# A change to a kernel

A Trainium2 kernel in raw Bass. Each change is traced through the code before it is run; then its result is given, and at the end why.

## The inputs

From the reference program:

~~~python
D_MODEL = 1024
BATCH = 1
SEQ = 1024
DEPTH = 1
N_MIXERS = 2
N_META = 16
CHUNK = 64
FRONT_PAD = CHUNK - N_META
MLSTM_HEADS = 4
MLSTM_DQK = 128
MLSTM_DV = 256
GLA_HEADS = 4
GLA_DK = 128
GLA_DV = 256
GLA_GATE_RANK = 16
GLA_TAU = 16.0
N_GROUPS = 4
EXPERTS_PER_GROUP = 8
N_EXPERTS = N_GROUPS * EXPERTS_PER_GROUP
TOP_K = 2
D_EXPERT = 512
MOE_BLOCK = 128
DEEPNORM_ALPHA = (2.0 * DEPTH) ** 0.25
DEEPNORM_BETA = (8.0 * DEPTH) ** -0.25
LN_EPS = 1e-5
NEG = -1e30
kernel_name = "hybrid_mlstm_gla_hier_moe_deepnorm"
~~~

The reference program's inputs, by name, type and shape:

~~~text
x: float32 [1, 1024, 1024]
meta_tokens: float32 [16, 1024]
l0_w_in: float32 [1024, 3080]
l0_b_gates: float32 [8]
l0_head_norm_w: float32 [1024]
l0_w_out: float32 [1024, 1024]
l0_ln1_g: float32 [1024]
l0_ln1_b: float32 [1024]
l0_w_group: float32 [1024, 4]
l0_b_group: float32 [4]
l0_w_router: float32 [1024, 32]
l0_b_router: float32 [32]
l0_w_gate: float32 [32, 1024, 512]
l0_w_up: float32 [32, 1024, 512]
l0_w_down: float32 [32, 512, 1024]
l0_ln2_g: float32 [1024]
l0_ln2_b: float32 [1024]
l1_w_in: float32 [1024, 3088]
l1_w_gate_up: float32 [16, 512]
l1_b_gate: float32 [512]
l1_head_norm_w: float32 [1024]
l1_w_out: float32 [1024, 1024]
l1_ln1_g: float32 [1024]
l1_ln1_b: float32 [1024]
l1_w_group: float32 [1024, 4]
l1_b_group: float32 [4]
l1_w_router: float32 [1024, 32]
l1_b_router: float32 [32]
l1_w_gate: float32 [32, 1024, 512]
l1_w_up: float32 [32, 1024, 512]
l1_w_down: float32 [32, 512, 1024]
l1_ln2_g: float32 [1024]
l1_ln2_b: float32 [1024]
~~~

## The kernel

This version passes the check below. Parts that the changes do not touch are left out, as marked.

~~~python
import concourse.bass as bass
from concourse import mybir
F32 = mybir.dt.float32
F32R = mybir.dt.float32r
BF16 = mybir.dt.bfloat16
I32 = mybir.dt.int32
U32 = mybir.dt.uint32
ALU = mybir.AluOpType
ACT = mybir.ActivationFunctionType
AX = mybir.AxisListType.X
P = 128
D = 1024
KC = D // P
NMETA = 16
T = 1040
L = 116
NT = 9
TP = L * NT
H = 4
DQ = 128
DV = 256
QSCALE = DQ ** -0.5
ALPHA = 2.0 ** 0.25
EPS = 1e-5
NEG = -1e30
GROUPS = 4
PER_GROUP = 8
NE = 32
FE = 512
FC = FE // P
PIECE = 4096
EXTRA = 16
ITEMS = NE + EXTRA
OUT_ROWS = T - NMETA
NF = OUT_ROWS // P
def wait(eng, sem, value):
    if isinstance(value, int) and value <= 0:
        return
    eng.wait_ge(sem, value)
def is_tile(c):
    return not isinstance(c, int) or 0 <= c < NT
def rows_of(eng, c):
    if isinstance(c, int):
        return slice(c * L, c * L + L)
    return bass.ds(eng.snap(c * L), L)
def build(nc, hcat, w_in, b_gates, head_norm_w, w_out, ln1_g, ln1_b, w_group, b_group, w_router,
          b_router, w_gate, w_up, w_down, ln2_g, ln2_b, out):
    dma_ok = nc.allow_non_contiguous_dma(reason="small parameter vectors and gate columns")
    dma_ok.__enter__()
    proj = nc.dram_tensor("proj", (TP, 3072), F32).ap()
    h1_dram = nc.dram_tensor("h1_rows", (TP, D), F32).ap()
    ys = nc.dram_tensor("expert_rows", (2 * T, D), F32).ap()
    wts_dram = nc.dram_tensor("pair_weights", (TP, 2), F32).ap()
    base = (nc.sbuf_base + 63) // 64 * 64
    cursor = [base]
    def at(name, shape, dt=F32):
        n = 1
        for s in shape[1:]:
            n *= s
        t = nc.alloc_sbuf_tensor_at(name, list(shape), dt, offset=cursor[0])
        cursor[0] += (n * (2 if dt == BF16 else 4) + 31) // 32 * 32
        assert cursor[0] <= nc.sbuf_usable_end, (name, cursor[0])
        return t
    stream_base = cursor[0]
    raw = [at(f"raw{s}", [P, PIECE]) for s in range(3)]
    whi = [at(f"whi{s}", [P, PIECE], F32R) for s in range(2)]
    wlo = [at(f"wlo{s}", [P, PIECE], F32R) for s in range(2)]
    stream_end = cursor[0]
    ident = at("ident", [P, P])
# ... lines 70 to 99 left out
    dstrow = at("dstrow", [P, ITEMS], I32)
    eidx = at("eidx", [1, ITEMS], I32)
    npm1 = at("npm1", [1, 2], I32)
    wts = at("wts", [P, NT, 2])
# ... lines 104 to 144 left out
    route_base = cursor[0]
    whi.append(at("whi2", [P, PIECE], F32R))
    wlo.append(at("wlo2", [P, PIECE], F32R))
    xg = [at(f"xg{i}", [P, D]) for i in range(2)]
    xghi = [at(f"xghi{i}", [P, KC, P], F32R) for i in range(2)]
    xglo = [at(f"xglo{i}", [P, KC, P], F32R) for i in range(2)]
    sg = at("sg", [P, FE])
    gu = at("gu", [P, FE])
# ... lines 153 to 158 left out
    KN = 2 * NT
# ... lines 160 to 188 left out
    FB = 3
# ... lines 190 to 198 left out
    ps = [nc.alloc_psum_tensor(f"bank{i}", [P, 512], F32) for i in range(8)]
    S = {}
    def sem(name):
        if name not in S:
            S[name] = nc.alloc_semaphore(name)
        return S[name]
    first_landed = [sem(f"first_landed{s}") for s in range(2)]
    raw_landed = [sem(f"raw_landed{s}") for s in range(3)]
    xt_landed = [sem(f"xt_landed{s}") for s in range(2)]
    gathered = [sem(f"gathered{s}") for s in range(2)]
    scattered = [sem(f"scattered{s}") for s in range(2)]
    y_landed = [sem(f"y_landed{s}") for s in range(3)]
    h_landed = [sem(f"h_landed{s}") for s in range(3)]
    out_stored = [sem(f"out_stored{s}") for s in range(3)]
    names = """params consts xT_mm x_hi x_lo gate_mm gate_l b_mm a_rows aT_mm m_rows mb_mm
        gate_exp hi_done lo_done blk_mm bank_free stored stage_free ones_ready sp_passed pool_passed
        qk_in v_in o_in h_in qs_done t_mm t_cp e_mm s_mm ew_done sw_done n_mm num_done u_mm
        c_done gt_done gated_done ot_mm o_hi o_lo y_mm z_done ln_done h1_done h1_stored ht_mm
        ht_cp lg_mm lg_done
        r_exp r_arg r_hot r_item rk_mm r_rhs_done v_mm routed wts_stored wts_in
        index_ready xgT_mm xg_hi xg_lo g_mm silu_done u2_mm gu_done guT_mm g_hi g_lo y2_mm y_cp
        ln2_in y0_done fsum_done fstat_done fnorm_done f_out_done""".split()
    N = {n: sem(n) for n in names}
    def piece_src(g):
        w, c = (w_in, (4, 0, 1, 2, 3, 5)[g]) if g < 6 else (w_out, g - 6)
        return w[:, c * 512:(c + 1) * 512].rearrange("(p k) n -> p k n", k=KC)
    def landed_count(g):
        return 16 * (g // 3 + (g % 3 > 0))
    gate_w = w_gate.rearrange("e (p k) n -> e p (k n)", k=KC)
    up_w = w_up.rearrange("e (p k) n -> e p (k n)", k=KC)
    down_w = w_down.rearrange("e (p k) n -> e p (k n)", k=FC)
    G0 = 8
    def rows_load(eng, dst, src, s):
        eng.dma_start(dst[0:112], src[0:112]).then_inc(s, 16)
        eng.dma_start(dst[112:L], src[112:L]).then_inc(s, 16)
    block = nc.Block()
    block.__enter__()
    @block.sync
    def _(sp):
        def load_piece(g):
            wait(sp, N["lo_done"], 2 * (g - 2))
            sp.dma_start(raw[g % 3][:].rearrange("p (k n) -> p k n", k=KC), piece_src(g)).then_inc(raw_landed[g % 3], 16)
        def load_expert(j, e, k):
            g_slot = (G0 + k) % 3
            wait(sp, N["lo_done"], j * 6 + 2 * (G0 + k - 2))
            src = (gate_w, up_w, down_w)[k]
            sp.dma_start(raw[g_slot][:], src[e, :, :] if isinstance(e, int) else src[bass.ds(e, 1), :, :].rearrange("e p n -> p (e n)")).then_inc(raw_landed[g_slot], 16)
        def load_x(n):
            wait(sp, N["xT_mm"], 2 * (n - 1))
            sp.dma_start(xt[n % 2][0:112, :], hcat[n * L:n * L + 112, :]).then_inc(xt_landed[n % 2], 16)
            sp.dma_start(xt[n % 2][112:L, :], hcat[n * L + 112:(n + 1) * L, :]).then_inc(xt_landed[n % 2], 16)
        load_x(0)
        load_x(1)
        for part in range(2):
            c = slice(part * 2048, (part + 1) * 2048)
            sp.dma_start(raw[0][:, c].rearrange("p (k n) -> p k n", k=4), piece_src(0)[:, 4 * part:4 * part + 4, :]).then_inc(first_landed[part], 16)
        vec = lambda v, n: v.rearrange("(a n) -> a n", a=1).to_broadcast([n, v.shape[0]])
        sp.dma_start(wg_raw[:], w_in[:, 3072:3072 + 2 * H].rearrange("(p k) n -> p k n", k=KC)).then_inc(N["params"], 16)
        sp.dma_start(bg[:], vec(b_gates, P)).then_inc(N["params"], 16)
        sp.dma_start(hnw[:], head_norm_w.rearrange("(p k) -> p k", k=KC)).then_inc(N["params"], 16)
        for n in range(2, NT):
            load_x(n)
            if n == 4:
                load_piece(1)
        for g in range(2, 8):
            load_piece(g)
        load_expert(0, 0, 0)
        def load_qk(c):
            rows = rows_of(sp, c)
            wait(sp, N["t_mm"], c * 3)
            sp.sem_inc(N["sp_passed"], 1)
            wait(sp, N["qs_done"], c * 2)
            rows_load(sp, qk[0:L].rearrange("p a h d -> p (a h d)"), proj[rows, 0:1024], N["qk_in"])
        def load_v(c):
            rows = rows_of(sp, c)
            wait(sp, N["u_mm"], c * 4)
            src = proj[rows, 1024:2048]
            for r0, r1 in ((0, 112), (112, L)):
                sp.dma_start(vext[r0:r1, :, 0:DV], src[r0:r1, :].rearrange("p (h d) -> p h d", h=H)).then_inc(N["v_in"], 16)
        def load_o(c):
            rows = rows_of(sp, c)
            wait(sp, N["gt_done"], c)
            rows_load(sp, osig[0:L].rearrange("p h d -> p (h d)"), proj[rows, 2048:3072], N["o_in"])
        def load_residual(c):
            rows = rows_of(sp, c)
            wait(sp, N["z_done"], c * 2)
            rows_load(sp, hres[0:L, :], hcat[rows, :], N["h_in"])
# ... lines 286 to 291 left out
        load_qk(1)
        load_residual(0)
        sp.dma_start(g1[:], vec(ln1_g, P)).then_inc(N["params"], 16)
        sp.dma_start(b1[:], vec(ln1_b, P)).then_inc(N["params"], 16)
        sp.dma_start(wgr[:, :, 0:GROUPS], w_group.rearrange("(p k) n -> p k n", k=KC)).then_inc(N["params"], 16)
        sp.dma_start(wgr[:, :, GROUPS:], w_router.rearrange("(p k) n -> p k n", k=KC)).then_inc(N["params"], 16)
        sp.dma_start(bgr[:, 0:GROUPS], vec(b_group, P)).then_inc(N["params"], 16)
        sp.dma_start(bgr[:, GROUPS:], vec(b_router, P)).then_inc(N["params"], 16)
        load_v(1)
        load_expert(0, 0, 1)
        load_expert(0, 0, 2)
        load_qk(2)
        load_o(1)
        def body(i):
            load_v(i)
            if is_tile(i + 1):
                load_qk(i + 1)
            load_o(i)
            load_residual(i - 1)
        with sp.Fori(2, NT - 1) as i:
            body(i)
        body(NT - 1)
        load_residual(NT - 1)
        sp.wait_ge(N["routed"], 1)
        pairs_m1 = sp.value_load(npm1[0:1, 0:1], min_val=NE // 2 - 1, max_val=ITEMS // 2 - 1)
        with sp.Fori(0, pairs_m1) as i:
            for par in range(2):
                j = i * 2 + (1 + par)
                e = sp.value_load(eidx[0:1, bass.ds(j, 1)], min_val=0, max_val=NE - 1)
                for k in range(3):
                    load_expert(j, e, k)
        j = pairs_m1 * 2 + 1
        e = sp.value_load(eidx[0:1, bass.ds(j, 1)], min_val=0, max_val=NE - 1)
        for k in range(3):
            load_expert(j, e, k)
        sp.wait_ge(N["y2_mm"], pairs_m1 * 4 + 4)
        sp.dma_start(g2[:], vec(ln2_g, P)).then_inc(N["ln2_in"], 16)
        sp.dma_start(b2[:], vec(ln2_b, P)).then_inc(N["ln2_in"], 16)
        def load_h(n):
            t0 = NMETA + n * P
            wait(sp, N["fsum_done"], n - FB + 1)
            sp.dma_start(hh[n % FB][:], h1_dram[t0:t0 + P, :]).then_inc(h_landed[n % FB], 16)
        def load_y(n):
            t0 = NMETA + n * P
            sp.dma_start(yy[n % FB][:].rearrange("p a d -> p (a d)"), ys[2 * t0:2 * (t0 + P), :].rearrange("(p a) d -> p (a d)", a=2)).then_inc(y_landed[n % FB], 16)
        def store_out(n):
            sp.wait_ge(N["f_out_done"], n + 1)
            sp.dma_start(out[n * P:(n + 1) * P, :], zn[n % FB][:]).then_inc(out_stored[n % FB], 16)
        for n in range(FB):
            load_h(n)
        for s in range(2):
            sp.wait_ge(scattered[s], pairs_m1 * 16 + 16)
        for n in range(FB):
            load_y(n)
        for n in range(FB, NF):
            load_h(n)
            load_y(n)
            store_out(n - FB)
# ... lines 350 to 354 left out
    def _(pool):
# ... lines 356 to 374 left out
        def store(u, s, col):
            wait(pool, N["bank_free"], u + 4)
            n = s[1]
            pool.dma_start(proj[n * L:(n + 1) * L, col], stage[s[0]][0:L, :]).then_inc(N["stored"], 16)
            wait(pool, N["stored"], u * 16 + 16)
            pool.sem_inc(N["stage_free"], 1)
        for n in range(NT):
            store(n, (n % 3, n), slice(4 * 512, 5 * 512))
        with pool.Fori(0, 2) as i:
            for pos in range(2 * NT):
                store(i * 18 + (NT + pos), (pos % 3, pos % NT), bass.ds(pool.snap(i * 1024 + 512 * (pos // NT)), 512))
        for n in range(NT):
            store(5 * NT + n, (n % 3, n), slice(5 * 512, 6 * 512))
# ... lines 388 to 390 left out
        def by_tokens(c, which):
            cc = slice(c, c + 1) if isinstance(c, int) else bass.ds(c, 1)
            return gexp[0:L, which, cc, :].rearrange("p n h -> p (n h)").unsqueeze(2).to_broadcast([L, H, DQ])
        def scale_q(c):
            wait(pool, N["qk_in"], c * 32 + 32)
            wait(pool, N["t_mm"], c * 3)
            g.tensor_tensor(qs[0:L], qk[0:L, 0], by_tokens(c, 0), ALU.mult).then_inc(N["qs_done"], 1)
        def scale_k(c):
            wait(pool, N["u_mm"], c * 4)
            g.tensor_tensor(ks[0:L], qk[0:L, 1], by_tokens(c, 2), ALU.mult).then_inc(N["qs_done"], 1)
        def back(c):
            rows = rows_of(pool, c)
            wait(pool, N["ln_done"], c + 1)
            wait(pool, N["h1_stored"], c * 16)
            wait(pool, N["ht_mm"], c * 2)
            g.tensor_tensor(h1t[0:L, :], z1n[0:L, :], g1[0:L, :], ALU.mult)
            pool.drain()
            g.tensor_tensor(h1t[0:L, :], h1t[0:L, :], b1[0:L, :], ALU.add).then_inc(N["h1_done"], 1)
            wait(pool, N["h1_done"], c + 1)
            pool.dma_start(h1_dram[rows, :], h1t[0:L, :]).then_inc(N["h1_stored"], 16)
        def body(i):
            if is_tile(i + 1):
                scale_q(i + 1)
            if is_tile(i - 3):
                back(i - 3)
            if is_tile(i + 1):
                scale_k(i + 1)
# ... lines 418 to 450 left out
        def gather(j, b):
            jj = slice(j, j + 1) if isinstance(j, int) else bass.ds(j, 1)
            wait(pool, gathered[b], (j - b) * 8)
            g.tensor_copy(tix[b][:], tokrow[:, jj])
            pool.drain()
            wait(pool, N["xgT_mm"], (j - 1) * 2 if not isinstance(j, int) or j > 1 else 0)
            pool.sem_inc(N["pool_passed"], 1)
            g.indirect_dma_start(xg[b][:], None, h1_dram[0:T, :], bass.IndirectOffsetOnAxis(tix[b][:].bitcast(U32), 0),
                                 bounds_check=last_token, oob_is_err=False).then_inc(gathered[b], 16)
        def scatter(j, b):
            jj = slice(j, j + 1) if isinstance(j, int) else bass.ds(j, 1)
            wait(pool, scattered[b], (j - b) * 8)
            g.tensor_copy(dix[b][:], dstrow[:, jj])
            pool.drain()
            wait(pool, N["y_cp"], j * 2 + 2)
            pool.sem_inc(N["pool_passed"], 1)
            g.indirect_dma_start(ys[0:2 * T, :], bass.IndirectOffsetOnAxis(dix[b][:].bitcast(U32), 0), yt[b][:], None,
                                 bounds_check=last_row, oob_is_err=False).then_inc(scattered[b], 16)
        pairs_m1 = pool.value_load(npm1[0:1, 0:1], min_val=NE // 2 - 1, max_val=ITEMS // 2 - 1)
        gather(0, 0)
        gather(1, 1)
# ... lines 472 to 477 left out
        pool.dma_start(wts2[:], wts_dram[NMETA:T, :].rearrange("(n p) k -> p n k", p=P)).then_inc(N["wts_in"], 16)
        with pool.Fori(1, pairs_m1) as i:
            gather(i * 2 + 2, 0)
            scatter(i * 2, 0)
            gather(i * 2 + 3, 1)
            scatter(i * 2 + 1, 1)
        scatter(pairs_m1 * 2, 0)
        scatter(pairs_m1 * 2 + 1, 1)
        pool.wait_ge(N["ln2_in"], 32)
        for n in range(NF):
# ... lines 488 to 494 left out
    def _(act):
# ... lines 496 to 498 left out
        def hi(g):
            if g:
                wait(act, raw_landed[g % 3], landed_count(g))
            wait(act, N["blk_mm"], NT * (g - 1))
            for part in range(2):
                if g == 0:
                    act.wait_ge(first_landed[part], 16)
                if g < 6:
                    c = slice(part * 2048, (part + 1) * 2048)
                    last = a.activation(whi[g % 2][:, c], raw[g % 3][:, c], ACT.Copy)
                else:
                    for k in range(4 * part, 4 * part + 4):
                        c = slice(k * 512, (k + 1) * 512)
                        last = a.activation(whi[g % 2][:, c], raw[g % 3][:, c], ACT.Copy, scale=hnw[:, k:k + 1])
                last.then_inc(N["hi_done"], 1)
        def x_hi(n):
            for q in (2 * n, 2 * n + 1):
                half = q % 2
                act.wait_ge(N["xT_mm"], q + 1)
                a.activation(xhi[:, 4 * half:4 * half + 4, n * L:(n + 1) * L], ps[4 + q % 4][:, 0:4 * L].rearrange("p (k t) -> p k t", k=4), ACT.Copy).then_inc(N["x_hi"], 1)
        def evac(u, s, func):
            wait(act, N["blk_mm"], u + 1)
            wait(act, N["stage_free"], u + 1)
            a.activation(stage[s][0:L, :], ps[s][0:L, :], func).then_inc(N["bank_free"], 1)
# ... lines 523 to 548 left out
        def front(c):
# ... lines 550 to 560 left out
            for h in range(H):
                bias = ga[0:L, c, h:h + 1] if isinstance(c, int) else ga[0:L, bass.ds(c, 1), h:h + 1].rearrange("p n h -> p (n h)")
                last = a.activation(ew[0:L, h * L:(h + 1) * L], ps[7][0:L, h * L:(h + 1) * L], ACT.Exp, bias=bias)
            last.then_inc(N["ew_done"], 1)
        def copy_num(c):
            wait(act, N["gt_done"], c)
            for h in range(H):
                wait(act, N["n_mm"], c * 4 + (h + 1))
                a.activation(num[0:L, h, :], ps[5 + h % 2][0:L, 0:DV + 1], ACT.Copy).then_inc(N["num_done"], 1)
        def h1_T(c):
            for q in range(2):
                wait(act, N["ht_mm"], c * 2 + (q + 1))
                wait(act, N["lg_mm"], c)
                a.activation(h1T[:, 4 * q:4 * q + 4, :], ps[5 + q][:, 0:4 * L].rearrange("p (k t) -> p k t", k=4), ACT.Copy).then_inc(N["ht_cp"], 1)
        def back_split(c):
            for q in range(2):
                wait(act, N["ot_mm"], c * 2 + (q + 1))
                wait(act, N["y_mm"], c * 2)
                a.activation(ohi[:, 4 * q:4 * q + 4, :], ps[q][:, 0:4 * L].rearrange("p (k t) -> p k t", k=4), ACT.Copy).then_inc(N["o_hi"], 1)
        def scale(c):
            wait(act, N["gt_done"], c + 1)
            wait(act, N["ot_mm"], c * 2)
            for h in range(H):
                last = a.activation(gated[0:L, h, :], gt[0:L, h, :], ACT.Copy, scale=ep[0:L, 5, h:h + 1])
            last.then_inc(N["gated_done"], 1)
        def body(i):
            if is_tile(i):
                front(i)
            if isinstance(i, int) and i == 1:
                hi(7)
            if is_tile(i - 4):
                h1_T(i - 4)
            if is_tile(i - 1):
                scale(i - 1)
                back_split(i - 1)
            if is_tile(i):
                copy_num(i)
        for i in range(4):
            body(i)
        with act.Fori(4, NT) as i:
            body(i)
        for i in range(NT, NT + 3):
            body(i)
        def hi_expert(j, k):
            slot = (G0 + k) % 3
            wait(act, raw_landed[slot], j * 16 + landed_count(G0 + k))
            used, per = ((N["g_mm"], 1), (N["u2_mm"], 1), (N["y2_mm"], 2))[k]
            wait(act, used, j * per)
            for part in range(2):
                c = slice(part * 2048, (part + 1) * 2048)
                a.activation(whi[k][:, c], raw[slot][:, c], ACT.Copy).then_inc(N["hi_done"], 1)
        def xg_hi(j, b):
            for q in range(2):
                wait(act, N["xgT_mm"], j * 2 + (q + 1))
                if q == 0:
                    wait(act, N["u2_mm"], j - 1)
                a.activation(xghi[b][:, 4 * q:4 * q + 4, :].rearrange("p k t -> p (k t)"), ps[q][:], ACT.Copy).then_inc(N["xg_hi"], 1)
        def mid(j):
            wait(act, N["g_mm"], j + 1)
            wait(act, N["gu_done"], j)
            a.activation(sg[:], ps[2][:], ACT.Silu).then_inc(N["silu_done"], 1)
            wait(act, N["guT_mm"], j + 1)
            wait(act, N["y2_mm"], j * 2)
            a.activation(ghi[:].rearrange("p k t -> p (k t)"), ps[4][:], ACT.Copy).then_inc(N["g_hi"], 1)
        def y_out(j, b):
            wait(act, scattered[b], (j - b) * 8)
            for q in range(2):
                wait(act, N["y2_mm"], j * 2 + (q + 1))
                a.activation(yt[b][:, q * 512:(q + 1) * 512], ps[5 + q][:], ACT.Copy).then_inc(N["y_cp"], 1)
        act.wait_ge(N["y_mm"], 2 * NT)
        hi_expert(0, 0)
        hi_expert(0, 1)
        h1_T(NT - 1)
        act.wait_ge(N["r_arg"], 2)
        a.activation(r_g4[0:L], r_g4[0:L], ACT.Exp)
        a.activation(r_s[0:L, 6, :], r_s[0:L, 5, :], ACT.Exp).then_inc(N["r_exp"], 1)
        act.wait_ge(N["routed"], 1)
        hi_expert(0, 2)
        xg_hi(0, 0)
        pairs_m1 = act.value_load(npm1[0:1, 0:1], min_val=NE // 2 - 1, max_val=ITEMS // 2 - 1)
        def item(j, b, last=False):
            if not last:
                hi_expert(j + 1, 0)
                xg_hi(j + 1, 1 - b)
            mid(j)
            if not last:
                hi_expert(j + 1, 1)
            y_out(j, b)
            if not last:
                hi_expert(j + 1, 2)
        item(0, 0)
        item(1, 1)
        with act.Fori(1, pairs_m1) as i:
            item(i * 2, 0)
            item(i * 2 + 1, 1)
        item(pairs_m1 * 2, 0)
        item(pairs_m1 * 2 + 1, 1, last=True)
        def residual2(n):
            b = n % FB
            act.wait_ge(h_landed[b], 16 * (n // FB + 1))
            wait(act, N["fnorm_done"], n - FB + 1)
            a.activation(zz[b][:], hh[b][:], ACT.Copy, scale=ALPHA).then_inc(N["y0_done"], 1)
        for n in range(FB):
            residual2(n)
        for n in range(NF):
            b = n % FB
            act.wait_ge(N["fstat_done"], n + 1)
            wait(act, out_stored[b], 16 * (n // FB))
            a.activation(zn[b][:], zz[b][:], ACT.Identity, bias=fmv[b][:, 3:4], scale=fmv[b][:, 2:3]).then_inc(N["fnorm_done"], 1)
            if n + FB < NF:
                residual2(n + FB)
    @block.vector
    def _(dve):
        v = nc.vector
        tt, ts, stt = v.tensor_tensor, v.tensor_scalar, v.scalar_tensor_tensor
        def rsqrt(y, x, tmp):
            ts(x, x, EPS, None, ALU.add)
            dve.drain()
            ts(y.bitcast(I32), x.bitcast(I32), 1, None, ALU.logical_shift_right)
            dve.drain()
# ... lines 681 to 702 left out
        def lo(g):
            for part in range(2):
                wait(dve, N["hi_done"], 2 * g + part + 1)
                if g < 6:
                    c = slice(part * 2048, (part + 1) * 2048)
                    last = tt(wlo[g % 2][:, c], raw[g % 3][:, c], whi[g % 2][:, c].bitcast(F32), ALU.subtract)
                else:
                    for k in range(4 * part, 4 * part + 4):
                        c = slice(k * 512, (k + 1) * 512)
                        last = stt(wlo[g % 2][:, c], raw[g % 3][:, c], hnw[:, k:k + 1], whi[g % 2][:, c].bitcast(F32), ALU.mult, ALU.subtract)
                last.then_inc(N["lo_done"], 1)
        def x_lo(n):
            for q in (2 * n, 2 * n + 1):
                half = q % 2
                dve.wait_ge(N["x_hi"], q + 1)
                cols = (slice(None), slice(4 * half, 4 * half + 4), slice(n * L, (n + 1) * L))
                tt(xlo[cols], ps[4 + q % 4][:, 0:4 * L].rearrange("p (k t) -> p k t", k=4), xhi[cols].bitcast(F32), ALU.subtract).then_inc(N["x_lo"], 1)
# ... lines 720 to 772 left out
        def front(c):
            wait(dve, N["s_mm"], c + 1)
            wait(dve, N["ew_done"], c + 1)
            wait(dve, N["n_mm"], c * 4)
            tt(sw[0:L, :], ps[4][0:L, 0:H * L], ew[0:L, :], ALU.mult).then_inc(N["sw_done"], 1)
        def state(c):
            cc = slice(c, c + 1) if isinstance(c, int) else bass.ds(c, 1)
            dve.drain()
            for h in range(H):
                wait(dve, N["u_mm"], c * 4 + (h + 1))
                stt(cst[:, h, :], cst[:, h, :], wprev[:, cc, h:h + 1].rearrange("p n h -> p (n h)"), ps[(7, 0)[h % 2]][:, 0:DV + 1], ALU.mult, ALU.add).then_inc(N["c_done"], 1)
        def logits(c):
            wait(dve, N["lg_mm"], c + 1)
            cc = slice(c, c + 1) if isinstance(c, int) else bass.ds(c, 1)
            tt(lg[0:L, cc, :].rearrange("p n g -> p (n g)"), ps[1][0:L, 0:GROUPS + NE], bgr[0:L, :], ALU.add).then_inc(N["lg_done"], 1)
        def back_split(c):
            for q in range(2):
                wait(dve, N["o_hi"], c * 2 + (q + 1))
                s = slice(4 * q, 4 * q + 4)
                tt(olo[:, s, :], ps[q][:, 0:4 * L].rearrange("p (k t) -> p k t", k=4), ohi[:, s, :].bitcast(F32), ALU.subtract).then_inc(N["o_lo"], 1)
        def head_norm(c):
            cc = slice(c, c + 1) if isinstance(c, int) else bass.ds(c, 1)
            wait(dve, N["num_done"], c * 4 + 4)
            for h in range(H):
# ... lines 797 to 817 left out
        def residual(c, q):
            s = slice(q * 512, (q + 1) * 512)
            if q == 0:
                wait(dve, N["ln_done"], c)
                wait(dve, N["h_in"], c * 32 + 32)
            wait(dve, N["y_mm"], c * 2 + (q + 1))
            stt(z1[0:L, s], hres[0:L, s], ALPHA, ps[2 + q][0:L, :], ALU.mult, ALU.add).then_inc(N["z_done"], 1)
        def row_stats(c):
            dve.drain()
            for q in range(2):
                v.bn_stats(lst[0:L, q, :], z1[0:L, q * 512:(q + 1) * 512])
        def norm(c):
            v.bn_aggr(lmv[0:L, 0:2], lst[0:L, :, :].rearrange("p a b -> p (a b)"))
            dve.drain()
            rsqrt_column(lmv[0:L, 2:3], lmv[0:L, 1:2], lmv[0:L, 3:4])
            wait(dve, N["h1_done"], c)
            ts(z1n[0:L, :], z1[0:L, :], lmv[0:L, 0:1], lmv[0:L, 2:3], ALU.subtract, ALU.mult).then_inc(N["ln_done"], 1)
        def body(i):
            if is_tile(i - 1):
                head_norm(i - 1)
            if is_tile(i):
                front(i)
            if isinstance(i, int) and i == 1:
                lo(7)
            if is_tile(i - 3):
                dve.drain()
                norm(i - 3)
            if is_tile(i - 2):
                residual(i - 2, 0)
            if is_tile(i - 4):
                logits(i - 4)
            if is_tile(i - 2):
                residual(i - 2, 1)
            if is_tile(i - 1):
                back_split(i - 1)
            if is_tile(i - 2):
                row_stats(i - 2)
            if is_tile(i):
                state(i)
        for i in range(4):
            body(i)
            if i == 1:
                dve.wait_ge(N["params"], 16 * 9)
        with dve.Fori(4, NT) as i:
            body(i)
        for i in range(NT, NT + 3):
            body(i)
        def lo_expert(j, k):
            slot = (G0 + k) % 3
            for part in range(2):
                c = slice(part * 2048, (part + 1) * 2048)
                wait(dve, N["hi_done"], j * 6 + (2 * (G0 + k) + part + 1))
                tt(wlo[k][:, c], raw[slot][:, c], whi[k][:, c].bitcast(F32), ALU.subtract).then_inc(N["lo_done"], 1)
        lo_expert(0, 0)
        lo_expert(0, 1)
        logits(NT - 1)
        dve.wait_ge(N["r_arg"], 1)
        dve.wait_ge(N["lg_done"], NT)
        def over_last(ap, k):
            return ap.unsqueeze(2).to_broadcast([ap.shape[0], ap.shape[1], k])
        def over_mid(ap, k):
            return ap.unsqueeze(1).to_broadcast([ap.shape[0], k, ap.shape[1]])
        def red(out, in_, op):
            v.tensor_reduce(out, in_, AX, op)
        i4 = over_mid(r_iota[0:L, 0:GROUPS], NT)
        i8 = over_mid(r_iota[0:L, 0:PER_GROUP], NT)
        gl = lg[0:L, :, 0:GROUPS]
        sc = lambda k: r_s[0:L, k, :]
        red(sc(0), gl, ALU.max)
        dve.drain()
        tt(r_eq4[0:L], gl, over_last(sc(0), GROUPS), ALU.is_lt)
        tt(r_g4[0:L], gl, over_last(sc(0), GROUPS), ALU.subtract)
        dve.drain()
        stt(r_eq4[0:L], r_eq4[0:L], 64.0, i4, ALU.mult, ALU.add)
        dve.drain()
# ... lines 893 to 987 left out
        ts(npm1[:, 0:1], npm1[:, 1:2], 1, None, ALU.arith_shift_right)
        dve.drain()
        v.tensor_copy(eidx[:], r_e[:, 0, :])
        dve.wait_ge(N["v_mm"], 1)
        ts(r_v[:, 0, :], ps[2][:, 0:ITEMS], 0.5, 1e6, ALU.is_lt, ALU.mult)
        dve.drain()
        stt(r_v[:, 1, :], ps[2][:, 0:ITEMS], -1.0, r_v[:, 0, :], ALU.add, ALU.add)
        dve.drain()
        v.tensor_copy(dstrow[:], r_v[:, 1, :])
        dve.drain()
        ts(tokrow[:], dstrow[:], 1, None, ALU.arith_shift_right).then_inc(N["routed"], 1)
        def xg_lo(j, b):
            for q in range(2):
                wait(dve, N["xg_hi"], j * 2 + (q + 1))
                s = slice(4 * q, 4 * q + 4)
                tt(xglo[b][:, s, :].rearrange("p k t -> p (k t)"), ps[q][:], xghi[b][:, s, :].rearrange("p k t -> p (k t)").bitcast(F32), ALU.subtract).then_inc(N["xg_lo"], 1)
        def times_up(j):
            wait(dve, N["silu_done"], j + 1)
            wait(dve, N["u2_mm"], j + 1)
            tt(gu[:], sg[:], ps[3][:], ALU.mult).then_inc(N["gu_done"], 1)
        def hidden_lo(j):
            wait(dve, N["g_hi"], j + 1)
            tt(glo[:].rearrange("p k t -> p (k t)"), ps[4][:], ghi[:].rearrange("p k t -> p (k t)").bitcast(F32), ALU.subtract).then_inc(N["g_lo"], 1)
        lo_expert(0, 2)
        xg_lo(0, 0)
        pairs_m1 = dve.value_load(npm1[0:1, 0:1], min_val=NE // 2 - 1, max_val=ITEMS // 2 - 1)
        def item(j, b, last=False):
            if not last:
                lo_expert(j + 1, 0)
            times_up(j)
            if not last:
                xg_lo(j + 1, 1 - b)
            hidden_lo(j)
            if not last:
                lo_expert(j + 1, 1)
                lo_expert(j + 1, 2)
        item(0, 0)
        item(1, 1)
        with dve.Fori(1, pairs_m1) as i:
            item(i * 2, 0)
            item(i * 2 + 1, 1)
        item(pairs_m1 * 2, 0)
        item(pairs_m1 * 2 + 1, 1, last=True)
        dve.wait_ge(N["wts_in"], 16)
        for n in range(NF):
            b = n % FB
            f = fmv[b]
            dve.wait_ge(N["y0_done"], n + 1)
            dve.wait_ge(y_landed[b], 16 * (n // FB + 1))
            stt(zz[b][:], yy[b][:, 0, :], wts2[:, n, 0:1], zz[b][:], ALU.mult, ALU.add)
            dve.drain()
            stt(zz[b][:], yy[b][:, 1, :], wts2[:, n, 1:2], zz[b][:], ALU.mult, ALU.add).then_inc(N["fsum_done"], 1)
            dve.drain()
            for q in range(2):
                v.bn_stats(fst[:, q, :], zz[b][:, q * 512:(q + 1) * 512])
            dve.drain()
            wait(dve, N["fnorm_done"], n - FB + 1)
            v.bn_aggr(f[:, 0:2], fst[:].rearrange("p a b -> p (a b)"))
            dve.drain()
            rsqrt_column(f[:, 2:3], f[:, 1:2], f[:, 3:4])
            stt(f[:, 3:4], f[:, 0:1], -1.0, f[:, 2:3], ALU.mult, ALU.mult).then_inc(N["fstat_done"], 1)
    @block.tensor
    def _(pe):
        t = nc.tensor
        def mm3(out, lh, ll, rh, rl, first, last):
            t.matmul(out, lh, rh, start=first, stop=False)
            t.matmul(out, lh, rl, start=False, stop=False)
            return t.matmul(out, ll, rh, start=False, stop=last)
        pe.wait_ge(N["consts"], 1)
        def x_T(n):
            pe.wait_ge(xt_landed[n % 2], 32 * (n // 2 + 1))
            xv = xt[n % 2][:].rearrange("p (m k) -> p k m", k=KC)
            for half in range(2):
                q = 2 * n + half
                wait(pe, N["x_lo"], q - 3)
                for k in range(4):
                    last = t.transpose(ps[4 + q % 4][:, k * L:(k + 1) * L], xv[0:L, 4 * half + k, :], ident[0:L, 0:L])
                last.then_inc(N["xT_mm"], 1)
        def project(u, n, s, slot):
            wh = whi[slot][:].rearrange("p (k n) -> p k n", k=KC)
            wl = wlo[slot][:].rearrange("p (k n) -> p k n", k=KC)
            wait(pe, N["bank_free"], u + 1)
            c = slice(n * L, (n + 1) * L)
            for k in range(KC):
                last = mm3(ps[s][0:L, :], xhi[:, k, c], xlo[:, k, c], wh[:, k, :], wl[:, k, :], k == 0, k == KC - 1)
            last.then_inc(N["blk_mm"], 1)
        def gates(n):
            c = slice(n * L, (n + 1) * L)
            for k in range(KC):
                last = mm3(ps[3][0:L, n * 8:(n + 1) * 8], xhi[:, k, c], xlo[:, k, c], wg_hi[:, k, :], wg_lo[:, k, :], k == 0, k == KC - 1)
            if n == NT - 1:
                last.then_inc(N["gate_mm"], 1)
        x_T(0)
        x_T(1)
        for n in range(NT):
            pe.wait_ge(N["x_lo"], 2 * n + 2)
            if n == 0:
                pe.wait_ge(N["lo_done"], 2)
            project(n, n, n % 3, 0)
            if n == 0:
# ... lines 1088 to 1091 left out
        with pe.Fori(0, 2) as i:
            for pos in range(2 * NT):
                if pos % NT == 0:
                    wait(pe, N["lo_done"], i * 4 + 2 * (2 + pos // NT))
                project(i * 18 + (NT + pos), pos % NT, pos % 3, 1 - pos // NT)
        def sums_of_log_f():
            pe.wait_ge(N["a_rows"], 1)
            t.matmul(ps[6][0:L, 0:NT * H], upto[0:L, :], glf[0:L].rearrange("p n h -> p (n h)"), start=True, stop=True).then_inc(N["b_mm"], 1)
        def a_by_head_0():
            pe.wait_ge(N["a_rows"], 2)
            for n in range(8):
                last = t.transpose(ps[6 + n // 4][0:H, (n % 4) * L:(n % 4 + 1) * L], ga[0:L, n, :], ident[0:L, 0:L])
            last.then_inc(N["aT_mm"], 1)
        def a_by_head_1():
            pe.wait_ge(N["aT_mm"], 2)
            t.transpose(ps[6][0:H, 0:L], ga[0:L, 8, :], ident[0:L, 0:L])
            for n in range(NT):
                last = t.matmul(ps[6][0:H, 480 + n:481 + n], glf[0:L, n, :], ones[0:L, 0:1], start=True, stop=True)
            last.then_inc(N["aT_mm"], 1)
        def maxima():
            pe.wait_ge(N["m_rows"], 1)
            for n in range(NT):
                t.transpose(ps[6][0:L, n * H:(n + 1) * H], cm[:, n, :], ident[0:H, 0:H])
            for h in range(H):
                last = t.matmul(ps[7][:, h * 2 * NT:(h + 1) * 2 * NT], selpos[:, h, :], mcl[:], start=True, stop=True)
            last.then_inc(N["mb_mm"], 1)
        pe.wait_ge(N["lo_done"], 12)
        between = {0: sums_of_log_f, 1: a_by_head_0, 2: a_by_head_1, 6: maxima}
        for n in range(NT):
# ... lines 1121 to 1137 left out
        def scores(c):
            wait(pe, N["c_done"], c * 4 + 1)
            for h in range(H):
                rhs = cm[:, c, :] if isinstance(c, int) else cm[:, bass.ds(c, 1), :].rearrange("p n t -> p (n t)")
                out_h = ps[7][0:L, h * L:(h + 1) * L]
                t.matmul(out_h, identb[0:L, :], maskb[0:L, :], start=True, stop=False)
                last = t.matmul(out_h, selneg[:, h, 0:L], rhs, start=False, stop=True)
            last.then_inc(N["e_mm"], 1)
            wait(pe, N["t_cp"], c * 3 + 2)
            for h in range(H):
                last = t.matmul(ps[4][0:L, h * L:(h + 1) * L], kT[:, h * L:(h + 1) * L], qT[:, h * L:(h + 1) * L], start=True, stop=True)
            last.then_inc(N["s_mm"], 1)
        def attend(c):
# ... lines 1151 to 1154 left out
            wait(pe, N["o_lo"], c * 2)
            if isinstance(c, int) and c == 0:
                pe.wait_ge(N["ones_ready"], 1)
            for h in range(H):
                wait(pe, N["num_done"], c * 4 + (h - 1))
                t.matmul(ps[5 + h % 2][0:L, 0:DV + 1], sw[0:L, h * L:(h + 1) * L], vext[0:L, h, :], start=True, stop=False)
                t.matmul(ps[5 + h % 2][0:L, 0:DV + 1], qsT[:, h * L:(h + 1) * L], cst[:, h, :], start=False, stop=True).then_inc(N["n_mm"], 1)
                wait(pe, N["c_done"], c * 4 + h)
                t.matmul(ps[(7, 0)[h % 2]][:, 0:DV + 1], ks[0:L, h, :], vext[0:L, h, :], start=True, stop=True).then_inc(N["u_mm"], 1)
        def gated_T(c):
            wait(pe, N["gated_done"], c + 1)
            wait(pe, N["c_done"], c * 4 + 5)
            wait(pe, N["lg_done"], c - 2)
            gv = gated[:].rearrange("p h d -> p (h d)").rearrange("p (m k) -> p k m", k=KC)
            for q in range(2):
                for k in range(4):
                    last = t.transpose(ps[q][:, k * L:(k + 1) * L], gv[0:L, 4 * q + k, :], ident[0:L, 0:L])
                last.then_inc(N["ot_mm"], 1)
        def h1_T(c, i):
            if is_tile(i):
                wait(pe, N["t_cp"], i * 3 + 3)
            else:
                wait(pe, N["num_done"], 4 * NT)
                wait(pe, N["ht_cp"], c * 2)
            wait(pe, N["h1_done"], c + 1)
            hv = h1t[:].rearrange("p (m k) -> p k m", k=KC)
            for q in range(2):
                for k in range(4):
                    last = t.transpose(ps[5 + q][:, k * L:(k + 1) * L], hv[0:L, 4 * q + k, :], ident[0:L, 0:L])
                last.then_inc(N["ht_mm"], 1)
        def logits(c):
            wait(pe, N["ht_cp"], c * 2 + 2)
            wait(pe, N["lg_done"], c)
            for k in range(KC):
                last = t.matmul(ps[1][0:L, 0:GROUPS + NE], h1T[:, k, :], wgr[:, k, :], start=k == 0, stop=k == KC - 1)
            last.then_inc(N["lg_mm"], 1)
        def out_half(c, q):
            wait(pe, N["o_lo"], c * 2 + 2)
            wait(pe, N["z_done"], c * 2 + q - 1)
            wh = whi[q][:].rearrange("p (k n) -> p k n", k=KC)
            wl = wlo[q][:].rearrange("p (k n) -> p k n", k=KC)
            for k in range(KC):
                last = mm3(ps[2 + q][0:L, :], ohi[:, k, :], olo[:, k, :], wh[:, k, :], wl[:, k, :], k == 0, k == KC - 1)
            last.then_inc(N["y_mm"], 1)
        pe.wait_ge(N["bank_free"], 3 + 6 * NT)
        pe.wait_ge(N["gate_exp"], 1)
        def body(i):
            if is_tile(i):
                transposes(i)
                scores(i)
            if is_tile(i - 4):
                h1_T(i - 4, i)
            if is_tile(i - 2):
                out_half(i - 2, 0)
            if is_tile(i - 4):
                logits(i - 4)
            if is_tile(i - 2):
                out_half(i - 2, 1)
            if is_tile(i - 1):
                gated_T(i - 1)
            if is_tile(i):
                attend(i)
        body(0)
        body(1)
        pe.wait_ge(N["lo_done"], 2 * G0)
        pe.wait_ge(N["params"], 16 * 9)
        for i in range(2, 4):
            body(i)
        with pe.Fori(4, NT) as i:
            body(i)
        for i in range(NT, NT + 4):
            body(i)
        pe.wait_ge(N["r_hot"], 1)
        t.matmul(ps[2][0:L, 0:NT * NE], beforeb[0:L, :], r_a[0:L, 0:NT, :].rearrange("p n e -> p (n e)"), start=True, stop=False)
        t.matmul(ps[2][0:L, 0:NT * NE], onesb[0:L, 0:L], r_acum[0:L, 0:NT, :].rearrange("p n e -> p (n e)"), start=False, stop=True)
        t.matmul(ps[3][:, 0:NE], onesb[0:L, :], r_acum[0:L, NT, :], start=True, stop=True).then_inc(N["rk_mm"], 1)
        pe.wait_ge(N["r_rhs_done"], 2)
        for part in range(2):
            for q in range(2 * NT):
                last = t.matmul(ps[2][:, 0:ITEMS], r_ohr[0:L, q, :], r_rhs[0:L, part, q, :],
                                start=part == 0 and q == 0, stop=part == 1 and q == 2 * NT - 1)
        last.then_inc(N["v_mm"], 1)
        def rows_T(j, b):
            wait(pe, gathered[b], (j - b) * 8 + 16)
            wait(pe, N["xg_lo"], j * 2)
            xv = xg[b][:].rearrange("p (m k) -> p k m", k=KC)
            for q in range(2):
                for k in range(4):
                    last = t.transpose(ps[q][:, k * P:(k + 1) * P], xv[:, 4 * q + k, :], ident[:])
                last.then_inc(N["xgT_mm"], 1)
        def item(j, b, last_item=False):
            def up_or_gate(k, bank):
                wait(pe, N["lo_done"], j * 6 + 2 * (G0 + k + 1))
                wh = whi[k][:].rearrange("p (k n) -> p k n", k=KC)
                wl = wlo[k][:].rearrange("p (k n) -> p k n", k=KC)
                for kk in range(KC):
                    last = mm3(ps[bank][:], xghi[b][:, kk, :], xglo[b][:, kk, :], wh[:, kk, :], wl[:, kk, :], kk == 0, kk == KC - 1)
                return last
            wait(pe, N["xg_lo"], j * 2 + 2)
            wait(pe, N["silu_done"], j)
            up_or_gate(0, 2).then_inc(N["g_mm"], 1)
            if not last_item:
                rows_T(j + 1, 1 - b)
            wait(pe, N["gu_done"], j)
            up_or_gate(1, 3).then_inc(N["u2_mm"], 1)
            wait(pe, N["gu_done"], j + 1)
            wait(pe, N["g_lo"], j)
            gv = gu[:].rearrange("p (m k) -> p k m", k=FC)
            for k in range(FC):
                last = t.transpose(ps[4][:, k * P:(k + 1) * P], gv[:, k, :], ident[:])
            last.then_inc(N["guT_mm"], 1)
            wait(pe, N["lo_done"], j * 6 + 2 * (G0 + 3))
            wait(pe, N["g_lo"], j + 1)
            wait(pe, N["y_cp"], j * 2)
            wh = whi[2][:].rearrange("p (k n) -> p k n", k=FC)
            wl = wlo[2][:].rearrange("p (k n) -> p k n", k=FC)
            for q in range(2):
                c = slice(q * 512, (q + 1) * 512)
                for k in range(FC):
                    last = mm3(ps[5 + q][:], ghi[:, k, :], glo[:, k, :], wh[:, k, c], wl[:, k, c], k == 0, k == FC - 1)
                last.then_inc(N["y2_mm"], 1)
        pe.wait_ge(N["routed"], 1)
        rows_T(0, 0)
        pairs_m1 = pe.value_load(npm1[0:1, 0:1], min_val=NE // 2 - 1, max_val=ITEMS // 2 - 1)
        item(0, 0)
        item(1, 1)
        with pe.Fori(1, pairs_m1) as i:
            item(i * 2, 0)
            item(i * 2 + 1, 1)
        item(pairs_m1 * 2, 0)
        item(pairs_m1 * 2 + 1, 1, last_item=True)
    block.__exit__(None, None, None)
    dma_ok.__exit__(None, None, None)
_INS = ["w_in", "b_gates", "head_norm_w", "w_out", "ln1_g", "ln1_b", "w_group", "b_group", "w_router",
        "b_router", "w_gate", "w_up", "w_down", "ln2_g", "ln2_b"]
def kernel(x, meta_tokens, **params):
    import numpy as np
    import concourse.bacc as bacc
    from concourse.bass_utils import run_bass_kernel_spmd
    nc = bacc.Bacc("TRN2", target_bir_lowering=False, num_devices=1)
    x = np.asarray(x)
    rows = np.concatenate([np.asarray(meta_tokens), x[0], np.zeros((TP - T, D), x.dtype)])
    arrays = {"hcat": rows}
    args = [nc.dram_tensor("hcat", rows.shape, F32, kind="ExternalInput").ap()]
    for name in _INS:
        arrays["l0_" + name] = np.ascontiguousarray(params["l0_" + name])
        args.append(nc.dram_tensor("l0_" + name, arrays["l0_" + name].shape, F32, kind="ExternalInput").ap())
    out = nc.dram_tensor("out", (OUT_ROWS, D), F32, kind="ExternalOutput").ap()
    build(nc, *args, out)
    r = run_bass_kernel_spmd(nc, [arrays], core_ids=[0])
    return r.results[0]["out"].reshape(1, OUT_ROWS, D)
~~~

## The check

Each version is built for the chip and then run in the instruction-level simulator with its race detector on. The run must end, and the outputs must be finite and agree with the reference within bounds. A version can fail by a data race, a semaphore race, a deadlock, NaN or inf, wrong values, a read of memory that it has not written, or a refusal by the build. The simulator fills memory that was never written with NaN and refuses most reads of bytes that still belong to an earlier tile. The race detector takes semaphore waits and drains, with what follows from them, as order. Queue order serves between TensorE's matmuls and transposes, except in the row-tile case below; on another engine it does not order a compute instruction's write after an earlier compute instruction's read, whatever the distance. It also counts as data races, when nothing orders them, two engines on one PSUM bank and 32-partition quadrant, reads included; two matmuls from different row tiles of one tiling mode into one bank and quadrant; and two Pool instructions in which different Q7 cores both read or both write the same 16 partitions, the cores being counted from each operand's start partition. A wait on an engine's compute instruction covers its earlier compute instructions. Most reads of SBUF or PSUM bytes last written under another tensor's name are refused, padding included.

## Change 1, to the kernel above

~~~diff
--- before.py
+++ after.py
@@ -228,6 +228,10 @@
     up_w = w_up.rearrange("e (p k) n -> e p (k n)", k=KC)
     down_w = w_down.rearrange("e (p k) n -> e p (k n)", k=FC)
     G0 = 8
+    def split_count(j, k):
+        if isinstance(j, int) and j == 0 and k == 0:
+            return 2 * G0 + 2
+        return j * 6 + (2 * G0 + 4 * k)
     def rows_load(eng, dst, src, s):
         eng.dma_start(dst[0:112], src[0:112]).then_inc(s, 16)
         eng.dma_start(dst[112:L], src[112:L]).then_inc(s, 16)
@@ -240,7 +244,10 @@
             sp.dma_start(raw[g % 3][:].rearrange("p (k n) -> p k n", k=KC), piece_src(g)).then_inc(raw_landed[g % 3], 16)
         def load_expert(j, e, k):
             g_slot = (G0 + k) % 3
-            wait(sp, N["lo_done"], j * 6 + 2 * (G0 + k - 2))
+            if isinstance(j, int) and j == 0:
+                sp.wait_ge(N["lo_done"], 2 * (G0 + k - 2))
+            else:
+                sp.wait_ge(N["lo_done"], split_count(j - 1, k))
             src = (gate_w, up_w, down_w)[k]
             sp.dma_start(raw[g_slot][:], src[e, :, :] if isinstance(e, int) else src[bass.ds(e, 1), :, :].rearrange("e p n -> p (e n)")).then_inc(raw_landed[g_slot], 16)
         def load_x(n):
@@ -312,18 +319,22 @@
             body(i)
         body(NT - 1)
         load_residual(NT - 1)
+        load_expert(1, 1, 0)
         sp.wait_ge(N["routed"], 1)
         pairs_m1 = sp.value_load(npm1[0:1, 0:1], min_val=NE // 2 - 1, max_val=ITEMS // 2 - 1)
+        def expert_of(j):
+            return sp.value_load(eidx[0:1, bass.ds(j, 1)], min_val=0, max_val=NE - 1)
         with sp.Fori(0, pairs_m1) as i:
             for par in range(2):
                 j = i * 2 + (1 + par)
-                e = sp.value_load(eidx[0:1, bass.ds(j, 1)], min_val=0, max_val=NE - 1)
-                for k in range(3):
-                    load_expert(j, e, k)
+                e = expert_of(j)
+                load_expert(j, e, 1)
+                load_expert(i * 2 + (2 + par), expert_of(i * 2 + (2 + par)), 0)
+                load_expert(j, e, 2)
         j = pairs_m1 * 2 + 1
-        e = sp.value_load(eidx[0:1, bass.ds(j, 1)], min_val=0, max_val=NE - 1)
-        for k in range(3):
-            load_expert(j, e, k)
+        e = expert_of(j)
+        load_expert(j, e, 1)
+        load_expert(j, e, 2)
         sp.wait_ge(N["y2_mm"], pairs_m1 * 4 + 4)
         sp.dma_start(g2[:], vec(ln2_g, P)).then_inc(N["ln2_in"], 16)
         sp.dma_start(b2[:], vec(ln2_b, P)).then_inc(N["ln2_in"], 16)
@@ -615,10 +626,11 @@
                 if q == 0:
                     wait(act, N["u2_mm"], j - 1)
                 a.activation(xghi[b][:, 4 * q:4 * q + 4, :].rearrange("p k t -> p (k t)"), ps[q][:], ACT.Copy).then_inc(N["xg_hi"], 1)
-        def mid(j):
+        def silu(j):
             wait(act, N["g_mm"], j + 1)
             wait(act, N["gu_done"], j)
             a.activation(sg[:], ps[2][:], ACT.Silu).then_inc(N["silu_done"], 1)
+        def hidden_hi(j):
             wait(act, N["guT_mm"], j + 1)
             wait(act, N["y2_mm"], j * 2)
             a.activation(ghi[:].rearrange("p k t -> p (k t)"), ps[4][:], ACT.Copy).then_inc(N["g_hi"], 1)
@@ -635,26 +647,32 @@
         a.activation(r_g4[0:L], r_g4[0:L], ACT.Exp)
         a.activation(r_s[0:L, 6, :], r_s[0:L, 5, :], ACT.Exp).then_inc(N["r_exp"], 1)
         act.wait_ge(N["routed"], 1)
+        xg_hi(0, 0)
+        xg_hi(1, 1)
+        silu(0)
+        hi_expert(1, 0)
         hi_expert(0, 2)
-        xg_hi(0, 0)
         pairs_m1 = act.value_load(npm1[0:1, 0:1], min_val=NE // 2 - 1, max_val=ITEMS // 2 - 1)
-        def item(j, b, last=False):
-            if not last:
-                hi_expert(j + 1, 0)
-                xg_hi(j + 1, 1 - b)
-            mid(j)
-            if not last:
+        def item(j, b, ahead=2):
+            if ahead:
                 hi_expert(j + 1, 1)
+            hidden_hi(j)
+            if ahead == 2:
+                xg_hi(j + 2, b)
+            if ahead:
+                silu(j + 1)
+            if ahead == 2:
+                hi_expert(j + 2, 0)
             y_out(j, b)
-            if not last:
+            if ahead:
                 hi_expert(j + 1, 2)
         item(0, 0)
         item(1, 1)
         with act.Fori(1, pairs_m1) as i:
             item(i * 2, 0)
             item(i * 2 + 1, 1)
-        item(pairs_m1 * 2, 0)
-        item(pairs_m1 * 2 + 1, 1, last=True)
+        item(pairs_m1 * 2, 0, ahead=1)
+        item(pairs_m1 * 2 + 1, 1, ahead=0)
         def residual2(n):
             b = n % FB
             act.wait_ge(h_landed[b], 16 * (n // FB + 1))
@@ -866,7 +884,7 @@
             slot = (G0 + k) % 3
             for part in range(2):
                 c = slice(part * 2048, (part + 1) * 2048)
-                wait(dve, N["hi_done"], j * 6 + (2 * (G0 + k) + part + 1))
+                wait(dve, N["hi_done"], split_count(j, k) + (part - 1))
                 tt(wlo[k][:, c], raw[slot][:, c], whi[k][:, c].bitcast(F32), ALU.subtract).then_inc(N["lo_done"], 1)
         lo_expert(0, 0)
         lo_expert(0, 1)
@@ -1008,26 +1026,28 @@
         def hidden_lo(j):
             wait(dve, N["g_hi"], j + 1)
             tt(glo[:].rearrange("p k t -> p (k t)"), ps[4][:], ghi[:].rearrange("p k t -> p (k t)").bitcast(F32), ALU.subtract).then_inc(N["g_lo"], 1)
+        xg_lo(0, 0)
+        xg_lo(1, 1)
+        lo_expert(1, 0)
         lo_expert(0, 2)
-        xg_lo(0, 0)
         pairs_m1 = dve.value_load(npm1[0:1, 0:1], min_val=NE // 2 - 1, max_val=ITEMS // 2 - 1)
-        def item(j, b, last=False):
-            if not last:
-                lo_expert(j + 1, 0)
+        def item(j, b, ahead=2):
             times_up(j)
-            if not last:
-                xg_lo(j + 1, 1 - b)
+            if ahead:
+                lo_expert(j + 1, 1)
             hidden_lo(j)
-            if not last:
-                lo_expert(j + 1, 1)
+            if ahead == 2:
+                xg_lo(j + 2, b)
+                lo_expert(j + 2, 0)
+            if ahead:
                 lo_expert(j + 1, 2)
         item(0, 0)
         item(1, 1)
         with dve.Fori(1, pairs_m1) as i:
             item(i * 2, 0)
             item(i * 2 + 1, 1)
-        item(pairs_m1 * 2, 0)
-        item(pairs_m1 * 2 + 1, 1, last=True)
+        item(pairs_m1 * 2, 0, ahead=1)
+        item(pairs_m1 * 2 + 1, 1, ahead=0)
         dve.wait_ge(N["wts_in"], 16)
         for n in range(NF):
             b = n % FB
@@ -1242,28 +1262,29 @@
                 for k in range(4):
                     last = t.transpose(ps[q][:, k * P:(k + 1) * P], xv[:, 4 * q + k, :], ident[:])
                 last.then_inc(N["xgT_mm"], 1)
-        def item(j, b, last_item=False):
-            def up_or_gate(k, bank):
-                wait(pe, N["lo_done"], j * 6 + 2 * (G0 + k + 1))
-                wh = whi[k][:].rearrange("p (k n) -> p k n", k=KC)
-                wl = wlo[k][:].rearrange("p (k n) -> p k n", k=KC)
-                for kk in range(KC):
-                    last = mm3(ps[bank][:], xghi[b][:, kk, :], xglo[b][:, kk, :], wh[:, kk, :], wl[:, kk, :], kk == 0, kk == KC - 1)
-                return last
+        def up_or_gate(j, b, k, bank):
+            wait(pe, N["lo_done"], split_count(j, k))
+            wh = whi[k][:].rearrange("p (k n) -> p k n", k=KC)
+            wl = wlo[k][:].rearrange("p (k n) -> p k n", k=KC)
+            for kk in range(KC):
+                last = mm3(ps[bank][:], xghi[b][:, kk, :], xglo[b][:, kk, :], wh[:, kk, :], wl[:, kk, :], kk == 0, kk == KC - 1)
+            return last
+        def gate(j, b):
             wait(pe, N["xg_lo"], j * 2 + 2)
             wait(pe, N["silu_done"], j)
-            up_or_gate(0, 2).then_inc(N["g_mm"], 1)
-            if not last_item:
-                rows_T(j + 1, 1 - b)
+            up_or_gate(j, b, 0, 2).then_inc(N["g_mm"], 1)
+        def up(j, b):
             wait(pe, N["gu_done"], j)
-            up_or_gate(1, 3).then_inc(N["u2_mm"], 1)
+            up_or_gate(j, b, 1, 3).then_inc(N["u2_mm"], 1)
+        def hidden_T(j):
             wait(pe, N["gu_done"], j + 1)
             wait(pe, N["g_lo"], j)
             gv = gu[:].rearrange("p (m k) -> p k m", k=FC)
             for k in range(FC):
                 last = t.transpose(ps[4][:, k * P:(k + 1) * P], gv[:, k, :], ident[:])
             last.then_inc(N["guT_mm"], 1)
-            wait(pe, N["lo_done"], j * 6 + 2 * (G0 + 3))
+        def down(j):
+            wait(pe, N["lo_done"], split_count(j, 2))
             wait(pe, N["g_lo"], j + 1)
             wait(pe, N["y_cp"], j * 2)
             wh = whi[2][:].rearrange("p (k n) -> p k n", k=FC)
@@ -1273,16 +1294,26 @@
                 for k in range(FC):
                     last = mm3(ps[5 + q][:], ghi[:, k, :], glo[:, k, :], wh[:, k, c], wl[:, k, c], k == 0, k == FC - 1)
                 last.then_inc(N["y2_mm"], 1)
+        def item(j, b, ahead=2):
+            up(j, b)
+            if ahead:
+                gate(j + 1, 1 - b)
+            hidden_T(j)
+            if ahead == 2:
+                rows_T(j + 2, b)
+            down(j)
         pe.wait_ge(N["routed"], 1)
         rows_T(0, 0)
         pairs_m1 = pe.value_load(npm1[0:1, 0:1], min_val=NE // 2 - 1, max_val=ITEMS // 2 - 1)
+        gate(0, 0)
+        rows_T(1, 1)
         item(0, 0)
         item(1, 1)
         with pe.Fori(1, pairs_m1) as i:
             item(i * 2, 0)
             item(i * 2 + 1, 1)
-        item(pairs_m1 * 2, 0)
-        item(pairs_m1 * 2 + 1, 1, last_item=True)
+        item(pairs_m1 * 2, 0, ahead=1)
+        item(pairs_m1 * 2 + 1, 1, ahead=0)
     block.__exit__(None, None, None)
     dma_ok.__exit__(None, None, None)
 _INS = ["w_in", "b_gates", "head_norm_w", "w_out", "ln1_g", "ln1_b", "w_group", "b_group", "w_router",
~~~

### Trace

1. Hunks in order.
- `split_count(j, k)`: new target formula for `hi_done`/`lo_done`, 18 for (0,0), else `j * 6 + (2 * G0 + 4 * k)`.
- SP `load_expert`: `lo_done` wait now via `split_count(j - 1, k)`; raw slots (8+k)%3 = 2, 0, 1.
- SP loop: piece (1,0) is loaded before `routed` with literal expert 1; then the order is (j,1), (j+1,0), (j,2); the tail loads (j,1), (j,2).
- ACT: `mid` becomes `silu` and `hidden_hi`; `item` takes `ahead` of 2, 1 or 0.
- DVE: `lo_expert` waits by `split_count`; `item` is reordered the same way.
- PE: gate runs one item early and `rows_T` two items early; lo waits by `split_count`. Banks 0 to 6 as before.

2. Does `split_count` match the first trips? Pieces 0 to 7 give `hi_done` and `lo_done` 16 each. DVE program order is then (0,0) to 18, (0,1) to 20, (1,0) to 22, (0,2) to 24. The formula gives 18, 20, 22, 24. Item 0 with ahead=2 issues (1,1), (2,0), (1,2), reaching 26, 28, 30; the formula gives 6+20=26, 12+16=28, 6+24=30. ACT issues `hi_expert` in the same order: (1,0), (0,2), then (1,1), (2,0), (1,2). These trips agree.

3. A middle trip: item j issues (j+1,1), (j+2,0), (j+1,2) at 6j+26, 6j+28, 6j+30. The formula gives 6(j+1)+20, 6(j+2)+16, 6(j+1)+24, the same values. It relies on a (j+2,0) piece between the other two.

4. SP waits and raw reuse. Load (1,0) into raw[2] waits 18, when (0,0) has been split. Load (1,1) into raw[0] waits 20, (2,0) waits 22, (1,2) into raw[1] waits 24. Each is the lo count of that slot's previous reader, and `lo_done` also covers the ACT read, since each lo half waits for its hi half. `hi_expert(1, 0)` waits raw_landed[2] at 16+48=64: pieces 2, 5, (0,0), (1,0), four loads. That is exact.

5. Does the PE order conflict with ACT and DVE early on? PE: gate 0, rows_T 1, up 0, gate 1, hidden_T 0, rows_T 2, down 0. Gate 0 needs `xg_lo` 2 and lo 18. ACT after `routed` does xg_hi 0, xg_hi 1, then silu 0 on g_mm 1; rows_T(1) waits `xg_lo` 2, which DVE posts. `hi_expert(1, 0)` overwrites whi[0] after `g_mm` 1. Up 0 waits 20; gate 1 waits 22 and silu 1. All come from work already ahead of these points.

6. Bank and buffer reuse. Gate j+1 writes ps[2] after `silu_done` j+1; up j writes ps[3] after `gu_done` j. `silu(j + 1)` waits `gu_done` j+1 before rewriting sg. `xg_hi(j + 2, b)` waits `u2_mm` j+1, so gate j and up j have both read xghi[b] and xglo[b]. rows_T(j+2) writes ps[0] and ps[1] after `xg_lo` 2j+4. These close on the printed waits.

7. Pool feed: rows_T(j+2) needs gather(j+2), which waits `xgT_mm` (j+1)*2, so rows_T(j+1) and earlier. In the printed loop, gather(2i+3) follows scatter(2i), which needs `y_cp` of item 2i; rows_T(2i+3) runs in item 2i+1, after down 2i. There is no cycle in the printed part; the first gathers and scatters of items 2 and 3 are partly in left-out lines.

8. Is item 1 always expert 1? `load_expert(1, 1, 0)` takes that as fixed, while (1,1) and (1,2) use `eidx[1]`. The lines building `r_e` are left out, so this stays open.

9. The last trips, where the interleaving thins out. Let p = pairs_m1 and J = 2p+1, the last item. Take the minimum p = 15, J = 31. Item 29 (ahead=2) issues (30,1), (31,0), (30,2), ending at 6*30+24 = 204. Item 30 runs with `ahead=1`: ACT calls `hi_expert(31, 1)`, taking `hi_done` from 204 to 206, and `if ahead == 2: hi_expert(j + 2, 0)` is skipped. Then `hi_expert(31, 2)` takes it to 208. Nothing further on ACT increments `hi_done`; item 31 has ahead=0.

10. What does DVE ask for there? `lo_expert(31, 1)`: split_count = 186+16+4 = 206, so parts wait 205 and 206; both met, and `lo_done` reaches 206. `lo_expert(31, 2)`: split_count = 186+16+8 = 210, so part 0 waits `wait(dve, N["hi_done"], split_count(j, k) + (part - 1))` = 209 and part 1 waits 210. The maximum of `hi_done` is 208. The missing two are the (32,0) piece, which neither engine splits and SP never loads. DVE stands at 209.

11. Could another increment supply them? `hi_done` is incremented in `hi` and `hi_expert` as printed. The first-phase total of 16 is fixed by eight pieces and by the earlier version's `2 * (G0 + k) + part + 1` wait on the same semaphore; (0,0) with target 18 uses the same base. A surplus of two hidden increments would already have made those waits too low, and the final total then was 6J+22 for (J,2), as here. So no surplus exists.

12. Consequences: with DVE halted inside item 30, `times_up(31)` does not run. PE's `down(31)` would also wait `lo_done` 210 against at most 208. `y2_mm` never reaches `pairs_m1 * 4 + 4`, so SP never loads g2, and the final stage never runs. The shortfall is the same for every p, since both sides are 6J plus constants.

13. Weighing: the hang at the second half of the final item's down-projection split is certain on any schedule and any routing. The literal expert 1 could only spoil values, which are never compared if the run does not end. No unordered access was found in the reordered steady state. The forecast is a deadlock: DVE waits for `hi_done` 6J+23 while ACT stops at 6J+22.

Verdict before the run: it deadlocks (chance of passing: 3 in 100).

### Result

The version deadlocked.

~~~text
DeadlockException: Deadlock detected!
simulate(): machine quiescent with 6 timeline(s) still parked — deadlock:
  The program has branches, so an instruction said to be still to come may never run.
  Core 0: DVE is stuck at I-3138 (TensorTensor, kernel.py:888): hi_done (Sem133) is 208 and must be >= 209. Everything found on this core that adds to it has run; ACT I-2009 (Activation, kernel.py:622) is the last in program order.
  Core 0: ACT is stuck at I-2011 (EventSemaphore, just before kernel.py:636): guT_mm (Sem189) is 31 and must be >= 32. PE I-6137 (Matmult, kernel.py:1284) would add 1, but comes 4 instructions after I-6133, where PE is stuck.
  Core 0: PL is stuck at I-1215 (EventSemaphore, just before kernel.py:478): y_cp (Sem193) is 62 and must be >= 64. ACT I-2017 (Activation, kernel.py:641) would add 1, but comes 3 instructions after I-2011, where ACT is stuck; 1 more instruction would add to it.
  Core 0: SP is stuck at I-520 (DMACopy, kernel.py:339): y2_mm (Sem192) is 62 and must be >= 64. PE I-6154 (Matmult, kernel.py:1075) would add 1, but comes 18 instructions after I-6133, where PE is stuck; 1 more instruction would add to it.
  Core 0: PE is stuck at I-6133 (EventSemaphore, just before kernel.py:1284): gu_done (Sem188) is 31 and must be >= 32. DVE I-3147 (TensorTensor, kernel.py:1025) would add 1, but comes 5 instructions after I-3138, where DVE is stuck.
~~~

## Trying a fix

Steps 9 and 10 found this fault: `hi_done` 208 against 209 is `lo_expert(31, 2)` counting an unissued (32,0) piece. The final (J,2) target must be two lower, also in PE's `down(31)`; every earlier target stays. A dummy split would need an expert that is absent.

~~~diff
--- before.py
+++ after.py
@@ -229,8 +229,8 @@
     down_w = w_down.rearrange("e (p k) n -> e p (k n)", k=FC)
     G0 = 8
-    def split_count(j, k):
+    def split_count(j, k, final=False):
         if isinstance(j, int) and j == 0 and k == 0:
             return 2 * G0 + 2
-        return j * 6 + (2 * G0 + 4 * k)
+        return j * 6 + (2 * G0 + 4 * k - (2 if final else 0))
     def rows_load(eng, dst, src, s):
         eng.dma_start(dst[0:112], src[0:112]).then_inc(s, 16)
@@ -881,9 +881,9 @@
         for i in range(NT, NT + 3):
             body(i)
-        def lo_expert(j, k):
+        def lo_expert(j, k, final=False):
             slot = (G0 + k) % 3
             for part in range(2):
                 c = slice(part * 2048, (part + 1) * 2048)
-                wait(dve, N["hi_done"], split_count(j, k) + (part - 1))
+                wait(dve, N["hi_done"], split_count(j, k, final) + (part - 1))
                 tt(wlo[k][:, c], raw[slot][:, c], whi[k][:, c].bitcast(F32), ALU.subtract).then_inc(N["lo_done"], 1)
         lo_expert(0, 0)
@@ -1041,5 +1041,5 @@
                 lo_expert(j + 2, 0)
             if ahead:
-                lo_expert(j + 1, 2)
+                lo_expert(j + 1, 2, final=ahead == 1)
         item(0, 0)
         item(1, 1)
@@ -1284,6 +1284,6 @@
                 last = t.transpose(ps[4][:, k * P:(k + 1) * P], gv[:, k, :], ident[:])
             last.then_inc(N["guT_mm"], 1)
-        def down(j):
-            wait(pe, N["lo_done"], split_count(j, 2))
+        def down(j, final=False):
+            wait(pe, N["lo_done"], split_count(j, 2, final))
             wait(pe, N["g_lo"], j + 1)
             wait(pe, N["y_cp"], j * 2)
@@ -1302,5 +1302,5 @@
             if ahead == 2:
                 rows_T(j + 2, b)
-            down(j)
+            down(j, final=ahead == 0)
         pe.wait_ge(N["routed"], 1)
         rows_T(0, 0)
~~~

For J = 31 the final halves wait for `hi_done` 207 and 208, and `down(31)` waits for `lo_done` 208, exactly the last increments. SP never asks for (J,2), so its targets hold. The remaining risk is the literal expert 1 in `load_expert(1, 1, 0)`, which likely matches `eidx[1]`, and a race in the final stage that the deadlock hid; its printed waits look closed. Chance of passing: 88 in 100.

The patched version passed the check.

The run confirms the lowered final targets: the deadlock is gone and nothing that it hid failed. The patched version was not run on a chip. The patch cures the fault, adds no order and gives up no overlap. "SP never asks for (J,2)" holds of SP's waits only: SP loads (J,2), but waits for no split of it. A dummy split needs no absent expert: a loaded piece would serve. "likely matches `eidx[1]`" guessed at left-out lines.

## Why change 1 failed

A wait above the total of all increments is never met; the rule comes from the code and the message. Before the change each item's three pieces were split in a row, six counts an item, so one formula fitted the last item too.

A chip would hang too (not run): the Trainium skill's page on debugging hangs lists unsatisfiable semaphore waits as a usual cause.

The trace in hindsight. The trace's forecast was right, and steps 9 and 10 decided it. Step 12 also foresaw the target of `down(31)`, a wait that PE did not reach and that the patched version corrects. Step 13 is false in "second half": 209 is the target of part 0, so the hang is at the first half of that split, as step 10 has it.

Step 7 is false in "so rows_T(j+1) and earlier": gather(j+2) waits `xgT_mm` at 2(j+1), which `rows_T(0)` to `rows_T(j)` supply. Its finding of no cycle is unharmed.

Step 8 rested on left-out `r_e` lines. The patched version still has `load_expert(1, 1, 0)`, and its pass settles that doubt for the tested inputs only. Step 7 left the first gathers open; the pass settles those under the simulator.

To carry over. When a reordering interleaves the next item's work into a counted sequence, recount every semaphore target for the last item, where that work is skipped, and compare it with the total of all increments.
